# A change to a kernel

A Trainium2 kernel in Tile for eight cores. Each change is traced through the code before it is run; then its result is given, and at the end why.

## The inputs

From the reference program:

~~~python
D_MODEL = 1024
BATCH = 1
SEQ = 256
DEPTH = 2
CTX_LEN = 256
GRID_W = 64
Q_BLOCK = 128
ROPE_BASE = 10000.0
NORM_EPS = 1e-6
MLA_HEADS = 8
MLA_NOPE = 64
MLA_ROPE = 32
MLA_V = 64
Q_LORA = 256
KV_LORA = 128
MLA_WIDTH = MLA_HEADS * MLA_V
CONV_CH = 512
CONV_WIDTH = 31
DIFF_HEADS = 4
DIFF_HD = 64
DIFF_WIDTH = DIFF_HEADS * 2 * DIFF_HD
N_BRANCH = 3
IN_SPLITS = (Q_LORA, KV_LORA, MLA_ROPE, 2 * CONV_CH, DIFF_WIDTH, DIFF_WIDTH, DIFF_WIDTH, N_BRANCH * D_MODEL)
IN_COLS = Q_LORA + KV_LORA + MLA_ROPE + 2 * CONV_CH + 3 * DIFF_WIDTH + N_BRANCH * D_MODEL
N_GROUPS = 4
EXPERTS_PER_GROUP = 8
N_EXPERTS = N_GROUPS * EXPERTS_PER_GROUP
TOP_K_IN_GROUP = 2
EXPERT_FF = 256
kernel_name = 'hybrid_mla_conformer_diffattn_hmoe_block'
~~~

The reference program's inputs, by name, type and shape, before any split over the cores:

~~~text
x: bfloat16 [1, 256, 1024]
c: bfloat16 [1, 1024]
ctx: bfloat16 [1, 256, 1024]
c_ctx: bfloat16 [1024]
w_ada: bfloat16 [2, 1024, 6144]
b_ada: bfloat16 [2, 6144]
norm1_g: bfloat16 [2, 1024]
w_in: bfloat16 [2, 1024, 6048]
q_norm_g: bfloat16 [2, 256]
w_uq: bfloat16 [2, 256, 768]
kv_norm_g: bfloat16 [2, 128]
w_ukv: bfloat16 [2, 128, 1024]
conv_w: bfloat16 [2, 31, 512]
conv_b: bfloat16 [2, 512]
conv_ln_g: bfloat16 [2, 512]
conv_ln_b: bfloat16 [2, 512]
lam_q1: bfloat16 [2, 64]
lam_k1: bfloat16 [2, 64]
lam_q2: bfloat16 [2, 64]
lam_k2: bfloat16 [2, 64]
diff_subln_g: bfloat16 [2, 128]
w_o_mla: bfloat16 [2, 512, 1024]
w_o_conv: bfloat16 [2, 512, 1024]
w_o_diff: bfloat16 [2, 512, 1024]
w_out: bfloat16 [2, 1024, 1024]
norm2_g: bfloat16 [2, 1024]
w_rg: bfloat16 [2, 1024, 4]
b_rg: bfloat16 [2, 4]
w_re: bfloat16 [2, 1024, 32]
b_re: bfloat16 [2, 32]
w_gate: bfloat16 [2, 32, 1024, 256]
w_up: bfloat16 [2, 32, 1024, 256]
w_down: bfloat16 [2, 32, 256, 1024]
final_g: bfloat16 [1024]
~~~

## The kernel

This version passes the check below. Parts that the changes do not touch are left out, as marked.

~~~python
import math
import numpy as np
from concourse import mybir
import concourse.bass as bass
F32 = mybir.dt.float32
BF = mybir.dt.bfloat16
FH = mybir.dt.float16
I32 = mybir.dt.int32
ACT = mybir.ActivationFunctionType
ALU = mybir.AluOpType
AX = mybir.AxisListType
GROUPS = [list(range(8))]
EPS = 1e-6
HS = 1.0 / 16.0
BIG = 1000.0
CAP = (16, 12)
C_GLU, C_DQ, C_DK, C_DV, C_G = 416, 1440, 1952, 2464, 2976
def input_shard_spec():
    ax = ("core_a", "core_b", "hbm")
    return {
        "x": (None, ax, None),
        "ctx": (None, ax, None),
        "w_ada": (None, None, ax),
        "b_ada": (None, ax),
    }
# ... lines 26 to 29 left out
    def ang(rot):
        n = rot // 4
        inv = (np.float32(10000.0) ** (-np.arange(n, dtype=np.float32) / np.float32(n))).astype(np.float32)
        return np.concatenate([row[:, None] * inv, col[:, None] * inv], axis=-1).astype(np.float32)
# ... lines 34 to 50 left out
def kernel(tc, ins, outs):
    nc = tc.nc
    V, S, T, PL, SY = nc.vector, nc.scalar, nc.tensor, nc.gpsimd, nc.sync
# ... lines 54 to 62 left out
    with ExitStack() as st:
# ... lines 64 to 70 left out
        class _WK:
            def tile(self, shape, dt, name):
                n = int(np.prod(shape[1:])) * (4 if dt == F32 else 2)
                if n > 1024:
                    return fp_.tile(shape, dt, name=name, tag="f")
                return hp_.tile(shape, dt, name=name, tag="h")
        wk = _WK()
        def stream(shape, src, dep=None):
            t = wsp.tile(shape, BF, name="wst", tag="ws")
            after(SY.dma_start(out=t[:], in_=src), dep)
            return t
        one = st.enter_context(tc.sbuf_pool(name="one", bufs=1))
        sm = st.enter_context(tc.sbuf_pool(name="sm", bufs=2))
        psp = st.enter_context(tc.psum_pool(name="psp", bufs=4))
        psa = st.enter_context(tc.psum_pool(name="psa", bufs=2))
        def ps(shape, dt=F32, name="ps"):
            return psp.tile(shape, dt, name=name, tag="b")
        S.preload_act_table_set("natural_log_exp_and_others")
        def after(ins, dep):
            if dep is not None:
                tc.add_manual_dep(ins.ins, dep.ins.name, mybir.DependencyInfo(mybir.DependencyClass.Sync, mybir.DependencyReason.DATA), reason="paced load")
        def sigmoid(out, x):
            P = x.shape[0]
            V.tensor_scalar(out, x, -44.0, None, op0=ALU.max)
            S.activation(out, out, ACT.Exp, scale=-1.0)
            S.activation(out, out, ACT.Ln, bias=ones[0:P, 0:1])
            S.activation(out, out, ACT.Exp, scale=-1.0)
        def ordered_pe():
            return tc.manual_schedule(engines={mybir.EngineType.PE})
        def ordered():
            E = mybir.EngineType
            return tc.manual_schedule(engines={E.PE, E.DVE, E.Activation, E.Pool})
        def gather(dst, src, pattern):
            with tc.collective(replica_groups=GROUPS, shared_outs=[dst], sems=1) as cc:
                inc = cc.remote_dma_broadcast_einops(dst, src, remote_sem=cc.sems[0], repeat=pattern)
                cc.wait_inc(cc.sems[0], inc, acquire=[dst])
        def a2a(dst, src, pattern, sizes=None):
            with tc.collective(replica_groups=GROUPS, shared_outs=[dst], sems=1) as cc:
                inc = cc.remote_dma_broadcast_einops(dst, src, remote_sem=cc.sems[0], rearrange=pattern, sizes=sizes)
                cc.wait_inc(cc.sems[0], inc, acquire=[dst])
        xrow = wk.tile([64, 1024], BF, name="xrow")
        rows = cst.tile([128, 128], BF, name="rows")
        rowb = cst.tile([128, 128], BF, name="rowb")
        rows64 = cst.tile([64, 64], BF, name="rows64")
        identb = cst.tile([128, 128], BF, name="identb")
        ident = cst.tile([128, 128], F32, name="ident")
# ... lines 117 to 120 left out
        def addrows(eng, tile, key, ap, at, n, base=0):
            off[key] = base + at
            eng.dma_start(out=tile[at : at + n, :], in_=ap)
# ... lines 124 to 129 left out
        def load_ada(l, dep=None):
            wada[l] = [stream([128, 8, 256], ins["w_ada"][l][:, 256 * i : 256 * i + 256].rearrange("(k p) c -> p k c", p=128), dep) for i in range(3)]
# ... lines 132 to 135 left out
        identh = cst.tile([128, 128], FH, name="identh")
        V.tensor_copy(identh[:], identb[:])
        V.tensor_copy(ident[:], identb[:])
        ones = cst.tile([128, 128], F32, name="ones")
        V.memset(ones[:], 1.0)
        eps = cst.tile([128, 1], F32, name="eps")
        V.memset(eps[:], EPS)
        vec = cst.tile([128, 256], F32, name="vec")
        cs = cst.tile([128, 8, 2, 2], FH, name="cs")
        xT = cst.tile([128, 8, 64], F32, name="xT")
        def prologue():
# ... lines 147 to 150 left out
            cth = cst.tile([128, 16], F32, name="cth")
# ... lines 152 to 163 left out
        v64 = cst.tile([64, 64], F32, name="v64")
        nlam = cst.tile([128, 2], F32, name="nlam")
        def load_late():
            addrows(SY, rowb, "qn", ins["q_norm_g"].rearrange("l (k p) -> (l k) p", p=128), 0, 4, 128)
            addrows(SY, rowb, "kvn", ins["kv_norm_g"][:, :], 4, 2, 128)
            addrows(SY, rowb, "n2", ins["norm2_g"].rearrange("l (k p) -> (l k) p", p=128), 6, 16, 128)
            addrows(SY, rowb, "fin", ins["final_g"].rearrange("(k p) -> k p", p=128), 22, 8, 128)
            addrows(SY, rowb, "sub", ins["diff_subln_g"][:, :], 30, 2, 128)
            for i, k in enumerate(("conv_b", "conv_ln_g", "conv_ln_b")):
                SY.dma_start(out=rows64[i * 16 : (i + 1) * 16, :], in_=ins[k].rearrange("l (k p) -> (l k) p", p=64))
            for i, k in enumerate(("lam_q1", "lam_k1", "lam_q2", "lam_k2")):
                SY.dma_start(out=rows64[48 + 2 * i : 50 + 2 * i, :], in_=ins[k][:, :])
        def late_vectors():
# ... lines 177 to 182 left out
            lamp = cst.tile([64, 4], F32, name="lamp")
# ... lines 184 to 187 left out
            lame = cst.tile([128, 4], F32, name="lame")
# ... lines 189 to 192 left out
        ropet = cst.tile([112, 2, 256], F32, name="ropet")
        roped = ropet[0:64]
        ropea = ropet
        ropek = cst.tile([48, 2, 64], F32, name="ropek")
        disp = cst.tile([64, 112], F32, name="disp")
        finr = cst.tile([32, 1024], BF, name="finr")
        def load_tables(dep):
            after(SY.dma_start(out=finr[:], in_=ins["final_g"][:].unsqueeze(0).to_broadcast([32, 1024])), dep)
            after(SY.dma_start(out=roped, in_=roped_d[:, :, :]), dep)
            after(SY.dma_start(out=ropea[64:112], in_=ropea_d[:, :, :]), dep)
            after(SY.dma_start(out=disp[:], in_=disp_d[:, :]), dep)
        def rsqrt(out, ss, n):
            P = ss.shape[0]
            S.activation(out, ss, ACT.Ln, scale=1.0 / n, bias=eps[0:P])
            S.activation(out, out, ACT.Exp, scale=-0.5)
        def bc(ap, axis, shape):
            return ap.unsqueeze(axis).to_broadcast(shape)
        adai = {}
        def ada_mm(l):
            aps = ps([128, 6, 4])
            for j in range(6):
                for k in range(8):
                    T.matmul(aps[:, j, :], wada[l][j // 2][:, k, (j % 2) * 128 : (j % 2) * 128 + 128], cs[:, k, :, :], start=(k == 0), stop=(k == 7))
            return aps
        def ada_send(l, aps):
            asb = sm.tile([128, 6, 4], F32, name="asb")
            V.tensor_copy(asb[:], aps[:])
            own = sm.tile([128, 2, 6], F32, name="aown")
            for s in range(2):
                V.tensor_tensor(own[:, s, :], asb[:, :, s], asb[:, :, 2 + s], op=ALU.add)
                o = off["bada"] + l * 6
                V.tensor_tensor(own[:, s, :], own[:, s, :], vec[:, o : o + 6], op=ALU.add)
            allc = one.tile([128, 8, 12], F32, name=f"adag{l}")
            gather(allc[:], own[:].rearrange("p s j -> p (s j)"), "R p f -> S p R f")
            return allc
        def ada_recv(l, allc):
            ada = one.tile([128, 2, 48], F32, name=f"ada{l}")
# ... lines 230 to 233 left out
            def scale(nm, q, g):
                sc = one.tile([128, 2, 8], F32, name=f"sc{l}{nm}")
                gv = vec[:, off[g] + 8 * l : off[g] + 8 * l + 8]
                V.scalar_tensor_tensor(sc[:], av[:, :, q, :], 1.0, bc(gv, 1, [128, 2, 8]), op0=ALU.add, op1=ALU.mult)
                res["sc" + nm] = sc[:]
# ... lines 239 to 241 left out
            return res
        def kst(ap, ns):
            return ap[:, 0:ns, :].rearrange("p s k -> p k s").unsqueeze(3).to_broadcast([128, 8, ns, 32])
        def norm_stat(xt, n, between=lambda: None):
            sq = wk.tile([128, 8, n], F32, name="sq")
            S.activation(sq[:], xt, ACT.Square)
            between()
            sk = sm.tile([128, n], F32, name="sk")
            V.tensor_reduce(sk[:], sq[:].rearrange("p k t -> p t k"), axis=AX.X, op=ALU.add)
            sps = ps([128, n])
            T.matmul(sps[:], ones[:], sk[:], start=True, stop=True)
            r = sm.tile([128, n], F32, name="rn")
            rsqrt(r[:], sps[:], 1024)
            return r
        def norm_mod(xt, n, ns, sc, sh, r=None):
            h = wk.tile([128, 8, n], F32, name="h")
            hv = h[:].rearrange("p k (s j) -> p k s j", s=ns)
            def scaled():
                V.tensor_tensor(hv, xt.rearrange("p k (s j) -> p k s j", s=ns), kst(sc, ns), op=ALU.mult)
            if r is None:
                r = norm_stat(xt, n, scaled)
            else:
                scaled()
            V.tensor_tensor(h[:], h[:], bc(r[:], 1, [128, 8, n]), op=ALU.mult)
            V.tensor_tensor(hv, hv, kst(sh, ns), op=ALU.add)
            return h
        def split(hi, lo, src, eng=None):
            S.copy(hi, src)
            V.tensor_tensor(lo, src, hi, op=ALU.subtract)
        W = [dict(), dict()]
        krw = [cst.tile([128, 8, 48], BF, name="krw")] * 2
        uqw = [cst.tile([128, 2, 112], BF, name=f"uqw{l}") for l in range(2)]
        for t_ in krw[:1] + uqw:
            V.memset(t_[:], 0.0)
        def load_proj(l, part, dep=None):
# ... lines 277 to 279 left out
            def ld(out, in_):
                after(SY.dma_start(out=out, in_=in_), dep)
            if part == 0:
                w["s"] = wp.tile([128, 8, 416], BF, name="w_s")
# ... lines 284 to 287 left out
                cw = wp.tile([31, 128], BF, name="w_cv")
# ... lines 289 to 291 left out
            if part == 1:
                w["qk"] = wp.tile([128, 8, 128], BF, name="w_qk")
                ld(w["qk"][:, :, 0:64], kp(wi[:, bass.ds(pid * 64 + C_DQ, 64)]))
                ld(w["qk"][:, :, 64:128], kp(wi[:, bass.ds(pid * 64 + C_DK, 64)]))
                w["dv"] = wp.tile([128, 8, 128], BF, name="w_dv")
                ld(w["dv"][:], kp(wi[:, bass.ds((pid // 2) * 128 + C_DV, 128)]))
                w["glu"] = wp.tile([128, 8, 128], BF, name="w_glu")
                ld(w["glu"][:, :, 0:64], kp(wi[:, bass.ds(pid * 64 + C_GLU, 64)]))
                ld(w["glu"][:, :, 64:128], kp(wi[:, bass.ds(pid * 64 + (C_GLU + 512), 64)]))
            if part == 2:
# ... lines 302 to 305 left out
                w["ukv"] = wp.tile([128, 128], BF, name="w_ukv")
                ld(w["ukv"][:], ins["w_ukv"][l][:, bass.ds(pid * 128, 128)])
            if part == 3:
                w["gt"] = wp.tile([128, 8, 384], BF, name="w_gt")
                ld(w["gt"][:], kp(wi[:, bass.ds(pid * 384 + C_G, 384)]))
        def build_diag(l):
            w = W[l]
            cw = w["cw"]
            cps = ps([128, 32], BF)
            T.transpose(cps[:, 0:31], cw[:], identb[0:31, 0:31])
            cwt = wp.tile([128, 31], F32, name="cwt")
            V.tensor_copy(cwt[:], cps[:, 0:31])
            dg = wp.tile([128, 31, 128], BF, name="dg")
            for t in range(31):
                V.tensor_scalar(dg[:, t, :], identb[:], cwt[:, t : t + 1], None, op0=ALU.mult)
            w["dg"] = dg
        def load_o(l, lo, hi, dep=None):
            w = W[l]
            for n, k in list(enumerate(("w_o_conv", "w_o_conv", "w_o_mla", "w_o_mla", "w_o_diff", "w_o_diff")))[lo:hi]:
                for i in (n % 2,):
                    w.setdefault("o", []).append(stream([128, 2, 1024], ins[k][l][256 * i : 256 * i + 256].rearrange("(k p) c -> p k c", p=128), dep))
        def load_tail(l, dep=None):
            w = W[l]
            w["out"] = [stream([128, 2, 1024], ins["w_out"][l][256 * i : 256 * i + 256].rearrange("(k p) c -> p k c", p=128), dep) for i in range(4)]
            wr = wp.tile([128, 8, 36], BF, name="w_r")
            SY.dma_start(out=wr[:, :, 0:4], in_=ins["w_rg"][l].rearrange("(k p) c -> p k c", p=128))
            SY.dma_start(out=wr[:, :, 4:36], in_=ins["w_re"][l].rearrange("(k p) c -> p k c", p=128))
            w["r"] = wp.tile([128, 8, 36], F32, name="w_rf")
            S.copy(w["r"][:], wr[:])
            br = wp.tile([1, 36], BF, name="b_r")
            SY.dma_start(out=br[:, 0:4], in_=ins["b_rg"][l : l + 1, :])
            SY.dma_start(out=br[:, 4:36], in_=ins["b_re"][l : l + 1, :])
            w["br"] = wp.tile([1, 36], F32, name="b_rf")
            S.copy(w["br"][:], br[:])
        def load_moe(l, dep=None):
            w = W[l]
            w["g"], w["u"], w["d"] = [], [], []
            for e in range(4):
                w["g"].append(stream([128, 8, 256], ins["w_gate"][l][bass.ds(pid * 4 + e, 1)].rearrange("o (k p) c -> p (o k) c", p=128), dep))
                w["u"].append(stream([128, 8, 256], ins["w_up"][l][bass.ds(pid * 4 + e, 1)].rearrange("o (k p) c -> p (o k) c", p=128), dep))
            for e in range(4):
                w["d"].append(stream([128, 2, 1024], ins["w_down"][l][bass.ds(pid * 4 + e, 1)].rearrange("o (k p) c -> p (o k) c", p=128), dep))
        krown = cst.tile([128, 2, 4, 64], FH, name="cown0")
# ... lines 349 to 351 left out
        t2k = cst.tile([48, 64], F32, name="t2k")
        V.memset(t2k[:], 0.0)
        t2a = cst.tile([112, 256], F32, name="t2a")
        V.memset(t2a[:], 0.0)
        ovc = cst.tile([128, 128], F32, name="ovc")
        def overflow(l, ns, To, ovi, ov, h2, x1, ada):
            ovt = one.tile([128, 4096], F32, name="ovt", tag="g16")
            wb = ovt[:, 0:1536].bitcast(BF)
            zb = ovt[:, 2048:4096]
            za = [zb[0:To, 512 * q : 512 * q + 512] for q in range(2)]
            zo = zb[:, 1024 : 1024 + 8 * To].rearrange("p (k t) -> p k t", k=8)
            hh = zb[:, 1536 : 1536 + 8 * To].bitcast(FH).rearrange("p (a k t) -> p a k t", a=2, k=8)
            ho = ovc[:, 0:To]
            hs = ovc[:, 64 : 64 + To].bitcast(FH).rearrange("p (a t) -> p a t", a=2)
            _, (flag,) = nc.values_load_multi_w_load_instructions(ovi[0:1, 0:1], min_val=0, max_val=2048)
            with tc.If(flag > 0):
                split(hh[:, 0], hh[:, 1], h2[:])
                cnt = sm.tile([To, 1], F32, name="cnt")
                V.memset(cnt[:], 0.0)
                for t_ in za:
                    V.memset(t_, 0.0)
                with tc.For_i(0, 32) as i:
                    oh_ = sm.tile([To, 32], F32, name="oh_")
                    V.tensor_scalar(oh_[:], disp[0:To, 80:112], cnt[:], None, op0=ALU.is_equal)
                    V.tensor_tensor(oh_[:], oh_[:], ov[:], op=ALU.mult)
                    wc = sm.tile([To, 1], F32, name="wc")
                    V.tensor_reduce(wc[:], oh_[:], axis=AX.X, op=ALU.add)
                    V.tensor_scalar(cnt[:], cnt[:], 1.0, None, op0=ALU.add)
                    for f in range(2):
                        gu = []
                        for j, nm in enumerate(("w_gate", "w_up")):
                            wt = wb[:, 1024 * j : 1024 * j + 1024].rearrange("p (k c) -> p k c", k=8)
                            SY.dma_start(out=wt, in_=ins[nm][l][bass.ds(i, 1)][:, :, 128 * f : 128 * f + 128].rearrange("o (k p) c -> p (o k) c", p=128))
                            gu.append(wt)
                        wd = wb[:, 2048:3072]
                        SY.dma_start(out=wd, in_=ins["w_down"][l][bass.ds(i, 1)][:, 128 * f : 128 * f + 128, :].rearrange("o p c -> (o p) c"))
                        ap_ = ps([128, 2, To])
                        for j in range(2):
                            for n in range(16):
                                T.matmul(ap_[:, j, :], gu[j][:, n // 2, :], hh[:, n % 2, n // 2, :], start=(n == 0), stop=(n == 15))
                        sigmoid(ho, ap_[:, 0, :])
                        V.tensor_tensor(ho, ho, ap_[:, 0, :], op=ALU.mult)
                        V.scalar_tensor_tensor(ho, ho, HS, ap_[:, 1, :], op0=ALU.mult, op1=ALU.mult)
                        split(hs[:, 0], hs[:, 1], ho)
                        for q in range(2):
                            yp = ps([To, 512])
                            for a in range(2):
                                T.matmul(yp[:], hs[:, a, :], wd[:, 512 * q : 512 * q + 512], start=(a == 0), stop=(a == 1))
                            V.scalar_tensor_tensor(za[q], yp[:], wc[:], za[q], op0=ALU.mult, op1=ALU.add)
                zt = ps([128, 8, To])
                for k in range(8):
                    T.transpose(zt[:, k, :], za[k // 4][:, 128 * (k % 4) : 128 * (k % 4) + 128], ident[0:To, 0:To])
                V.tensor_tensor(zo.rearrange("p k (s j) -> p k s j", s=ns), zt[:].rearrange("p k (s j) -> p k s j", s=ns), kst(ada["g2"], ns), op=ALU.mult)
                V.tensor_tensor(x1[:], x1[:], zo, op=ALU.add)
        def front(xt, ada, r1):
            h = norm_mod(xt, 64, 2, ada["sc1"], ada["sh1"], r1)
            hown = wk.tile([128, 2, 8, 64], FH, name="hown")
            split(hown[:, 0], hown[:, 1], h[:])
            hG = one.tile([128, 2, 8, 8, 64], FH, name="hG", tag="g16")
            with tc.collective(replica_groups=GROUPS, shared_outs=[hG[:]], sems=2) as cc:
                incs = []
                for a in range(2):
                    incs.append(cc.remote_dma_broadcast_einops(hG[:, a].rearrange("p r k t -> p r (k t)"), hown[:, a].rearrange("p k t -> p (k t)"), remote_sem=cc.sems[a], repeat="R p f -> S p R f"))
                for a in range(2):
                    cc.wait_inc(cc.sems[a], incs[a], acquire=[hG[:, a]])
            return hown, hG
        def layer(l, xt, ada, hown, hG, after_g, after_qk, after_c, hook, hook1, hook1b, hook2):
# ... lines 419 to 428 left out
            csq = wk.tile([128, 3, 64], F32, name="csq")
# ... lines 430 to 434 left out
            rr = sm.tile([128, 128], F32, name="rr")
            rsqrt(rr[:, 0:64], ssp[:, 0, :], 256)
            rsqrt(rr[:, 64:128], ssp[:, 1, :], 128)
            cn = wk.tile([128, 4, 64], F32, name="cn")
# ... lines 439 to 449 left out
            cG = g8.tile([128, 8, 2, 4, 64], FH, name="cG", tag="g8")
# ... lines 451 to 455 left out
            def proj(out, wt, a, n):
                for k in range(8):
                    mm = T.matmul(out, wt[:, k, :], hG[:, a, :, k, 0:n], start=(a == 0 and k == 0), stop=(a == 1 and k == 7))
                return mm
            with ordered_pe():
# ... lines 461 to 466 left out
            sg = wk.tile([64, 8, To], F32, name="sg")
            sigmoid(sg[:], gps[64:128])
            uu = wk.tile([64, 8, To], F32, name="uu")
            V.tensor_tensor(uu[:], sg[:], gps[0:64], op=ALU.mult)
            after_qk(mqk)
            dq = wk.tile([64, 2, 256], F32, name="dq")
            dk = wk.tile([64, 2, 256], F32, name="dk")
            for dst, b in ((dq, 0), (dk, 64)):
                for s in range(2):
                    if s == 1 and dst is dq and l == 1:
                        continue
                    S.copy(dst[:, s, :].rearrange("p (r j) -> p r j", j=32), qkps[b : b + 64, :, 32 * s : 32 * s + 32])
                t2 = wk.tile([64, 256], F32, name="t2d")
                V.tensor_tensor(t2[32:64, :], dst[0:32, 0, :], roped[0:32, 1, :], op=ALU.mult)
# ... lines 481 to 483 left out
            dv = wk.tile([128, 4, 128], F32, name="dv")
            dvt = wk.tile([128, 2, 256], F32, name="dvt")
            for s in range(2):
                S.copy(dvt[:, s, :].rearrange("p (r j) -> p r j", j=32), dvp[:, :, 32 * s : 32 * s + 32])
            dvps = ps([128, 4, 128])
            for kt in range(4):
                T.transpose(dvps[:, kt, :], dvt[:].rearrange("p s t -> p (s t)")[:, 128 * kt : 128 * kt + 128], ident[:])
            V.tensor_copy(dv[:], dvps[:])
            qps = ps([112, 8, 64])
            for i in range(4):
                c, a = i // 2, i % 2
                mm = T.matmul(qps[:], w["uq"][:, c, :], cG[:, :, a, c, :], start=(i == 0), stop=(i == 3))
            kps = ps([128, 8, 64])
            for a in range(2):
                T.matmul(kps[:], w["ukv"][:], cG[:, :, a, 2, :], start=(a == 0), stop=(a == 1))
            if l == 0:
                after_c(mm)
            aq = wk.tile([112, 2, 256], F32, name="aq")
            ak = wk.tile([112, 2, 256], F32, name="ak")
            for s in range(ns):
                S.copy(aq[:, s, :].rearrange("p (r j) -> p r j", j=32), qps[:, :, 32 * s : 32 * s + 32])
            V.tensor_tensor(t2a[96:112, :], aq[64:80, 0, :], ropea[64:80, 1, :], op=ALU.mult)
            V.tensor_tensor(t2a[64:80, :], aq[96:112, 0, :], ropea[96:112, 1, :], op=ALU.mult)
            V.tensor_tensor(aq[64:112, 0, :], aq[64:112, 0, :], ropea[64:112, 0, :], op=ALU.mult)
            V.tensor_tensor(aq[64:112, 0, :], aq[64:112, 0, :], t2a[64:112, :], op=ALU.add)
            for s in range(2):
                S.copy(ak[0:64, s, :].rearrange("p (r j) -> p r j", j=32), kps[0:64, :, 32 * s : 32 * s + 32])
                V.tensor_tensor(ak[64:112, s, :].rearrange("p (r j) -> p r j", j=32), cG[0:48, :, 0, 3, 32 * s : 32 * s + 32], cG[0:48, :, 1, 3, 32 * s : 32 * s + 32], op=ALU.add)
            avt = wk.tile([128, 2, 256], F32, name="avt")
            for s in range(2):
                V.tensor_copy(avt[64:128, s, :].rearrange("p (r j) -> p r j", j=32), kps[64:128, :, 32 * s : 32 * s + 32])
            avps = ps([128, 4, 64])
            for kt in range(4):
                T.transpose(avps[:, kt, :], avt[64:128].rearrange("p s t -> p (s t)")[:, 128 * kt : 128 * kt + 128], ident[64:128, 64:128])
            av = wk.tile([128, 4, 64], F32, name="av")
            V.tensor_copy(av[:], avps[:])
            def scores(q, k, scale, s, i):
                k0 = 0 if s == 0 else 256
                nk = 512 - k0
                sp = psa.tile([128, 512], F32, name="sp", tag="sp")
                sc_mm[0:] = [T.matmul(sp[:, 0:nk], q[:, s, 128 * i : 128 * i + 128], k[:].rearrange("p s t -> p (s t)")[:, k0:512], start=True, stop=True)]
                mx = sm.tile([128, 1], F32, name="mx")
                V.tensor_reduce(mx[:], sp[:, 0:nk], axis=AX.X, op=ALU.max)
                V.tensor_scalar(mx[:], mx[:], -scale, None, op0=ALU.mult)
                pr = atp.tile([128, 512], F32, name="pr")
                rs = sm.tile([128, 1], F32, name="rs")
                S.activation(pr[:, 0:nk], sp[:, 0:nk], ACT.Exp, bias=mx[:], scale=scale, accum_out=rs[:])
                V.reciprocal(rs[:], rs[:])
                V.tensor_scalar(pr[:, 0:nk], pr[:, 0:nk], rs[:], None, op0=ALU.mult)
                return pr
            def mix(pr, v, d, s, i, dst):
                kts = list(range(0 if s == 0 else 2, 4))
                nn = len(kts)
                tp = psa.tile([128, 4, 128], F32, name="tp", tag="tp")
                for n in range(nn):
                    T.transpose(tp[:, n, :], pr[:, 128 * n : 128 * n + 128], ident[:])
                pt = atp.tile([128, 4, 128], F32, name="pt")
                (S.copy if i else V.tensor_copy)(pt[:, 0:nn, :], tp[:, 0:nn, :])
                op = ps([d, 128])
                for n, kt in enumerate(kts):
                    T.matmul(op[:], v[:, kt, :], pt[:, n, :], start=(n == 0), stop=(n == nn - 1))
                V.tensor_copy(dst[:, 4 * i : 4 * i + 4, 32 * s : 32 * s + 32], op[:].rearrange("p (r j) -> p r j", j=32))
            sbd = one.tile([128, 8, To], F32, name="sbd")
            sba = one.tile([64, 8, To], F32, name="sba")
            rbd = one.tile([128, 8, To], F32, name="rbd")
            rba = one.tile([64, 8, To], F32, name="rba")
            rbc = one.tile([64, 8, To], F32, name="rbc")
            def conv():
                up = one.tile([128, 2, 286], FH, name="upad")
                V.memset(up[:], 0.0)
                nt = 256 if l == 0 else 128
                if l == 0:
                    for s in range(2):
                        src = uu[:, :, 32 * s : 32 * s + 32]
                        hi = up[64 * s : 64 * s + 64, 0, 15:271].rearrange("p (r j) -> p r j", j=32)
                        lo = up[64 * s : 64 * s + 64, 1, 15:271].rearrange("p (r j) -> p r j", j=32)
                        V.tensor_copy(hi, src)
                        hi0 = hi
                        if s == 1:
                            h0 = wk.tile([64, 8, 32], FH, name="uh0")
                            V.tensor_copy(h0[:], src)
                            hi0 = h0[:]
                        V.tensor_tensor(lo, src, hi0, op=ALU.subtract)
                else:
                    uhl = wk.tile([64, 2, 256], FH, name="uhl")
                    src = uu[:, :, 0:32]
                    hi = uhl[:, 0, :].rearrange("p (r j) -> p r j", j=32)
                    lo = uhl[:, 1, :].rearrange("p (r j) -> p r j", j=32)
                    V.tensor_copy(hi, src)
                    V.tensor_tensor(lo, src, hi, op=ALU.subtract)
                    V.tensor_copy(up[0:64, :, 15:158], uhl[:, :, 0:143])
                    V.tensor_copy(up[64:128, :, 0:143], uhl[:, :, 113:256])
                vps = ps([128, 256])
                for t in range(31):
                    for a in range(2):
                        T.matmul(vps[:, 0:nt], w["dg"][:, t, :], up[:, a, t : t + nt], start=(t == 0 and a == 0), stop=(t == 30 and a == 1))
                sbc = one.tile([64, 8, To], F32, name="sbc")
                if l == 0:
                    for s in range(2):
                        S.activation(sbc[:, :, 32 * s : 32 * s + 32], vps[64 * s : 64 * s + 64, :].rearrange("p (r j) -> p r j", j=32), ACT.Copy)
                else:
                    for s in range(2):
                        S.activation(sbc[:, 4 * s : 4 * s + 4, :], vps[64 * s : 64 * s + 64, 0:128].rearrange("p (r j) -> p r j", j=32), ACT.Copy)
                a2a(rbc[:], sbc[:], "R p S f -> S p R f")
            sbg = g8.tile([128, 8, 3, To], F32, name="sbg", tag="g8")
            rbg = g8.tile([128, 8, 3, To], F32, name="rbg", tag="g8")
            def gate_chunk(c):
                gp = ps([128, 8, To])
                np_ = 2 if l == 0 else 1
                for i in range(8 * np_):
                    k, a = i // np_, i % np_
                    T.matmul(gp[:], w["gt"][:, k, 128 * c : 128 * c + 128], hG[:, a, :, k, 0:To], start=(i == 0), stop=(i == 8 * np_ - 1))
                gt = wk.tile([128, 8, To], F32, name="gt")
                V.tensor_scalar(gt[:], gp[:], -44.0, None, op0=ALU.max)
                S.activation(gt[:], gt[:], ACT.Exp, scale=-1.0)
                S.activation(gt[:], gt[:], ACT.Ln, bias=ones[:, 0:1])
                S.activation(sbg[:, :, c, :], gt[:], ACT.Exp, scale=-1.0)
            def conv_norm():
                bcv = lambda i: v64[:, 16 * i + 8 * l : 16 * i + 8 * l + 8].unsqueeze(2).to_broadcast([64, 8, To])
                cu = wk.tile([64, 8, To], F32, name="cu")
                V.tensor_tensor(cu[:], rbc[:], bcv(0), op=ALU.add)
                cq2 = wk.tile([64, 8, To], F32, name="cq2")
                S.activation(cq2[:], cu[:], ACT.Square)
                lnp = ps([64, 2, To])
                for r in range(8):
                    T.matmul(lnp[:, 0, :], ones[0:64, 0:64], cu[:, r, :], start=(r == 0), stop=(r == 7))
                for r in range(8):
                    T.matmul(lnp[:, 1, :], ones[0:64, 0:64], cq2[:, r, :], start=(r == 0), stop=(r == 7))
                mean = sm.tile([64, To], F32, name="mean")
                V.tensor_scalar(mean[:], lnp[:, 0, :], 1.0 / 512, None, op0=ALU.mult)
                m2 = sm.tile([64, To], F32, name="m2")
                V.tensor_tensor(m2[:], mean[:], mean[:], op=ALU.mult)
                var = sm.tile([64, To], F32, name="var")
                V.scalar_tensor_tensor(var[:], lnp[:, 1, :], 1.0 / 512, m2[:], op0=ALU.mult, op1=ALU.subtract)
                V.tensor_scalar(var[:], var[:], 0.0, None, op0=ALU.max)
                rl = sm.tile([64, To], F32, name="rl")
                rsqrt(rl[:], var[:], 1)
                V.tensor_tensor(cu[:], cu[:], bc(mean[:], 1, [64, 8, To]), op=ALU.subtract)
                V.tensor_tensor(cu[:], cu[:], bc(rl[:], 1, [64, 8, To]), op=ALU.mult)
                V.tensor_tensor(cu[:], cu[:], bcv(1), op=ALU.mult)
                V.tensor_tensor(cu[:], cu[:], bcv(2), op=ALU.add)
                ct = wk.tile([64, 8, To], F32, name="ct")
                sigmoid(ct[:], cu[:])
                V.tensor_tensor(ct[:], ct[:], cu[:], op=ALU.mult)
                return ct
# ... lines 629 to 637 left out
            def flush():
                (q, k, v, d, scale, s, i, dst), pr = pend.pop(0)
                mix(pr, v, d, s, i, dst)
                if s == ns - 1 and i == 1 and d == 128:
                    a2a(rbd[:], dst[:], "R p S f -> S p R f")
            ob = one.tile([128, 2, 12, To], FH, name="ob")
            def put(src, c0):
                hi0 = wk.tile([64, 8, To], FH, name="phi")
                V.tensor_copy(hi0[:], src)
                for b in range(2):
                    sv = src.rearrange("p (c b) t -> p c b t", b=2)[:, :, b, :]
                    hv = hi0[:].rearrange("p (c b) t -> p c b t", b=2)[:, :, b, :]
                    S.copy(ob[64 * b : 64 * b + 64, 0, c0 : c0 + 4, :], sv)
                    V.tensor_tensor(ob[64 * b : 64 * b + 64, 1, c0 : c0 + 4, :], sv, hv, op=ALU.subtract)
            def diff_post():
                dd = wk.tile([128, 4, To], F32, name="dd")
                rv = rbd[:].rearrange("p (h m) t -> p h m t", m=2)
                V.scalar_tensor_tensor(dd[:], rv[:, :, 1, :], nlam[:, l : l + 1], rv[:, :, 0, :], op0=ALU.mult, op1=ALU.add)
                d2 = wk.tile([128, 4, To], F32, name="d2")
# ... lines 657 to 659 left out
                rd = wk.tile([128, 4 * To], F32, name="rd")
                rsqrt(rd[:], dps[:], 128)
                sg_ = sm.tile([128, 1], F32, name="subg")
# ... lines 663 to 665 left out
            nj = len(jobs)
            g0, g1, g2 = (lambda c=c: gate_chunk(c) for c in range(3))
            norm = lambda: put(conv_norm()[:], 0)
            nop = lambda: None
            extra, then = ({2: conv, 3: g0, 5: g1, 6: g2}, {4: norm, 6: diff_post}) if l == 0 else ({1: g0, 2: g1, 3: g2}, {1: norm})
            if l == 1:
                conv()
            for n, jb in enumerate(jobs):
                q, k, v, d, scale, s, i, dst = jb
                pr = scores(q, k, scale, s, i)
                if l == 1 and n == nj - 1:
                    after_c(sc_mm[-1])
                pend.append((jb, pr))
                extra.get(n, nop)()
                if len(pend) > 1:
                    flush()
                then.get(n, nop)()
            flush()
            with tc.collective(replica_groups=GROUPS, shared_outs=[rba[:], rbg[:]], sems=2) as cc:
# ... lines 685 to 689 left out
            if l == 1:
                diff_post()
            tail_ = ordered()
            tail_.__enter__()
            yps = {}
            def branch(b):
                yps[b] = ps([128, 8, To])
                for m in range(8):
                    for i in range(8):
                        c, a = i // 2, i % 2
                        T.matmul(yps[b][:, m, :], w["o"][2 * b + c // 2][:, c % 2, 128 * m : 128 * m + 128], ob[:, a, 4 * b + c, :], start=(i == 0), stop=(i == 7))
# ... lines 701 to 705 left out
            yb = wk.tile([128, 8, To], F32, name="yb")
            yt = [wk.tile([128, 8, To], F32, name="yt") for _ in range(2)]
# ... lines 708 to 711 left out
            yh = wk.tile([128, 2, 8, To], FH, name="yh")
# ... lines 713 to 723 left out
            x1 = one.tile([128, 8, To], F32, name="x1")
            x1v = x1[:].rearrange("p k (s j) -> p k s j", s=ns)
            V.tensor_tensor(x1v, op_[:].rearrange("p k (s j) -> p k s j", s=ns), kst(ada["g1"], ns), op=ALU.mult)
            V.tensor_tensor(x1[:], x1[:], xt[:, :, 0:To], op=ALU.add)
            h2 = norm_mod(x1[:], To, ns, ada["sc2"], ada["sh2"])
            C = CAP[l]
            NA = 2 if l == 0 else 1
# ... lines 731 to 734 left out
            lg = sm.tile([To, 36], F32, name="lg")
            V.tensor_copy(lg[:], lp[:])
            hook1b()
            h2t = [wk.tile([To, 1024], FH, name=f"h2t{a}") for a in range(NA)]
# ... lines 739 to 745 left out
            gm = sm.tile([To, 1], F32, name="gm")
            V.tensor_reduce(gm[:], lg[:, 0:4], axis=AX.X, op=ALU.max)
            oh = sm.tile([To, 4], F32, name="oh")
            V.tensor_scalar(oh[:], lg[:, 0:4], gm[:], None, op0=ALU.is_ge)
            V.tensor_scalar(oh[:], oh[:], 1.0, 1.0e30, op0=ALU.subtract, op1=ALU.mult)
            em = sm.tile([To, 32], F32, name="em")
            V.tensor_tensor(em[:].rearrange("p (g e) -> p g e", g=4), lg[:, 4:36].rearrange("p (g e) -> p g e", g=4), oh[:].unsqueeze(2).to_broadcast([To, 4, 8]), op=ALU.add)
            m8 = sm.tile([To, 8], F32, name="m8")
            V.max(m8[:], em[:])
            nm1 = sm.tile([To, 1], F32, name="nm1")
            V.tensor_scalar(nm1[:], m8[:, 0:1], -1.0, None, op0=ALU.mult)
            mk = sm.tile([To, 32], F32, name="mk")
# ... lines 758 to 760 left out
            pm = sm.tile([To, 32], F32, name="pm")
            V.scalar_tensor_tensor(pm[:], mk[:], -BIG, pos[:], op0=ALU.mult, op1=ALU.add)
            G = wk.tile([To, 32, C], FH, name="G")
# ... lines 764 to 766 left out
            rx = one.tile([128, 2, 8, 4 * NA, 4 * C], FH, name="rx", tag="g16")
# ... lines 768 to 770 left out
            for hf in range(2):
                sbx = g8.tile([128, 8, 4 * NA, 4 * C], FH, name="sbx", tag="g8")
# ... lines 773 to 779 left out
            for hf in range(2):
                cc.wait_inc(cc.sems[hf], rxs[hf], acquire=[rx[:, hf]])
            rx_cc.__exit__(None, None, None)
            ngm = sm.tile([To, 1], F32, name="ngm")
            V.tensor_scalar(ngm[:], gm[:], -1.0, None, op0=ALU.mult)
            ge = sm.tile([To, 4], F32, name="ge")
            gs = sm.tile([To, 1], F32, name="gs")
            S.activation(ge[:], lg[:, 0:4], ACT.Exp, bias=ngm[:], accum_out=gs[:])
            ee = sm.tile([To, 32], F32, name="ee")
            S.activation(ee[:], em[:], ACT.Exp, bias=nm1[:])
            V.scalar_tensor_tensor(ee[:], em[:], m8[:, 1:2], ee[:], op0=ALU.is_ge, op1=ALU.mult)
            es = sm.tile([To, 1], F32, name="es")
# ... lines 792 to 794 left out
            cb = sm.tile([To, 32], F32, name="cb")
            V.tensor_scalar(cb[:], ee[:], es[:], 1.0 / HS, op0=ALU.mult, op1=ALU.mult)
            cbh = sm.tile([To, 32, 2], FH, name="cbh")
            V.tensor_copy(cbh[:, :, 0], cb[:])
            V.tensor_tensor(cbh[:, :, 1], cb[:], cbh[:, :, 0], op=ALU.subtract)
            def hidden(out, x, u):
                sigmoid(out, x)
                V.tensor_tensor(out, out, x, op=ALU.mult)
                V.scalar_tensor_tensor(out, out, HS, u, op0=ALU.mult, op1=ALU.mult)
            rby, hids, sbys, gups, pace = [], {}, {}, {}, []
            def gu_half(e, hf):
                if hf == 0:
                    gups[e] = ps([128, 4, 8 * C])
                for j in range(4):
                    wt = w["g" if j < 2 else "u"][e]
                    for i in range(4 * NA):
                        k, a = i // NA, i % NA
                        mm_ = T.matmul(gups[e][:, j, :], wt[:, 4 * hf + k, 128 * (j % 2) : 128 * (j % 2) + 128], rx[:, hf, :, i, C * e : C * e + C], start=(hf == 0 and j == 0 and i == 0), stop=(hf == 1 and j == 3 and i == 4 * NA - 1))
                return mm_
            def gate_up(e, mid=lambda: None):
                if e > 0:
                    gu_half(e, 0)
                gu_half(e, 1)
                mid()
                ap_ = gups[e]
                hid = wk.tile([128, NA, 2, 8 * C], FH, name="hid")
                hf_ = wk.tile([128, 2, 8 * C], F32, name="hf_")
                hidden(hf_[:], ap_[:, 0:2, :], ap_[:, 2:4, :])
                S.copy(hid[:, 0], hf_[:])
                if NA == 2:
                    V.tensor_tensor(hid[:, 1], hf_[:], hid[:, 0], op=ALU.subtract)
                hids[e] = hid
            def down(e):
                if e % 2 == 0:
                    sbys[e // 2] = g8.tile([8 * C, 2, NA, 1024], FH, name="sby", tag="g8")
                sby, hid = sbys[e // 2], hids[e]
                for q in range(2):
                    yp = ps([8 * C, 512])
                    for i in range(2 * NA):
                        f, a = i // NA, i % NA
                        T.matmul(yp[:], hid[:, a, f, :], w["d"][e][:, f, 512 * q : 512 * q + 512], start=(i == 0), stop=(i == 2 * NA - 1))
                    yv = sby[:, e % 2, :, 512 * q : 512 * q + 512]
                    if l == 1:
                        V.scalar_tensor_tensor(yv[:, 0], yp[:], csl[:, e : e + 1], gr[:, 512 * q : 512 * q + 512], op0=ALU.mult, op1=ALU.mult)
                    else:
                        S.activation(yv[:, 0], yp[:], ACT.Identity, scale=csl[:, e : e + 1])
                    if NA == 2:
                        V.scalar_tensor_tensor(yv[:, 1], yp[:], csl[:, e : e + 1], yv[:, 0], op0=ALU.mult, op1=ALU.subtract)
                if e % 2 == 1:
                    rb = g8.tile([8 * C, 2, NA, 1024], FH, name="rby", tag="g8")
                    a2a(rb[:].rearrange("p e a d -> p (e a d)"), sby[:].rearrange("p e a d -> p (e a d)"), "R (S c) f -> S (R c) f", {"c": C})
                    rby.append(rb)
            pace.append(gu_half(0, 0))
            csp = ps([C, 32, 2])
            for e in range(32):
                T.matmul(csp[:, e, :], G[:, e, :], cbh[:, e, :], start=True, stop=True)
            cso = sm.tile([C, 32], F32, name="cso")
            V.tensor_reduce(cso[:], csp[:], axis=AX.X, op=ALU.add)
            csl = sm.tile([8 * C, 4], F32, name="csl")
            a2a(csl[:], cso[:], "R c (S e) -> S (R c) e", {"e": 4})
            Gp = wk.tile([To, 4, 8, C], FH, name="Gp")
            V.tensor_copy(Gp[:].rearrange("p e r c -> p r e c"), G[:].rearrange("p (r e) c -> p r e c", e=4))
            gtp = ps([8 * C, 4, To], FH)
            for e in range(4):
                T.transpose(gtp[:, e, :], Gp[:, e].rearrange("p r c -> p (r c)"), identh[0:To, 0:To])
            GT = wk.tile([8 * C, 4, To], FH, name="GT")
            V.tensor_copy(GT[:], gtp[:])
            ov = sm.tile([To, 32], F32, name="ov")
            V.scalar_tensor_tensor(ov[:], pos[:], float(C), mk[:], op0=ALU.is_ge, op1=ALU.mult)
            ovn = sm.tile([To, 1], F32, name="ovn")
            V.tensor_reduce(ovn[:], ov[:], axis=AX.X, op=ALU.add)
            V.tensor_tensor(ov[:], ov[:], cb[:], op=ALU.mult)
            ovp = ps([1, 1])
            T.matmul(ovp[:], ovn[:], ones[0:To, 0:1], start=True, stop=True)
            ovi = sm.tile([1, 1], I32, name="ovi")
            V.tensor_copy(ovi[:], ovp[:])
            tail_.__exit__(None, None, None)
            if l == 1:
                with tc.manual_schedule(engines={mybir.EngineType.PE}):
                    for f_, e in ((gate_up, 0), (gate_up, 1), (gate_up, 2), (down, 0)):
                        f_(e)
                    gate_up(3, lambda: overflow(l, ns, To, ovi, ov, h2, x1, ada))
                    down(1)
                zq = [ps([32, 512]) for _ in range(2)]
                def combine(hf):
                    for q in range(2):
                        for e in range(2):
                            T.matmul(zq[q][:], GT[:, 2 * hf + e, :], rby[hf][:, e, 0, 512 * q : 512 * q + 512], start=False, stop=(hf == 1 and e == 1))
                with tc.manual_schedule(engines={mybir.EngineType.PE}):
                    for k in range(8):
                        T.matmul(zq[k // 4][:, 128 * (k % 4) : 128 * (k % 4) + 128], x1[:, k, :], ident[:], start=(k % 4 == 0), stop=False)
                    down(2)
                    down(3)
                    combine(0)
                    combine(1)
                return zq
            with tc.manual_schedule(engines={mybir.EngineType.PE}):
                for f_, e in ((gate_up, 0), (gate_up, 1), (gate_up, 2), (down, 0), (gate_up, 3), (down, 1), (down, 2), (down, 3)):
                    f_(e)
            hook2(pace)
            overflow(l, ns, To, ovi, ov, h2, x1, ada)
            zp = ps([128, 8, To])
            for hf in range(2):
                for m in range(8):
                    for i in range(2 * NA):
                        e, a = i // NA, i % NA
                        T.matmul(zp[:, m, :], rby[hf][:, e, a, 128 * m : 128 * m + 128], GT[:, 2 * hf + e, :], start=(hf == 0 and m == 0 and i == 0), stop=(hf == 1 and m == 7 and i == 2 * NA - 1))
            z = wk.tile([128, 8, To], F32, name="z")
            zv = z[:].rearrange("p k (s j) -> p k s j", s=ns)
            V.tensor_tensor(zv, zp[:].rearrange("p k (s j) -> p k s j", s=ns), kst(ada["g2"], ns), op=ALU.mult)
            x2 = one.tile([128, 8, To], F32, name=f"x2_{l}")
            V.tensor_tensor(x2[:], z[:], x1[:], op=ALU.add)
            return x2
        SY.dma_start(out=ropek[:], in_=ropek_d[bass.ds(pid, 1)].rearrange("o p a t -> (o p) a t"))
# ... lines 909 to 920 left out
        def after_c0(dep):
            load_proj(0, 3, dep)
            load_o(0, 0, 6, dep)
            load_tail(0, dep)
            load_ada(1, dep)
            load_moe(0, dep)
        M1 = 8 * CAP[1]
        gr = one.tile([M1, 1024], FH, name="gr")
        res1 = []
        def hook2(pace):
            for p in range(4):
                load_proj(1, p, pace[0])
            load_o(1, 0, 4)
            build_diag(1)
            res1.append(ada_recv(1, own1[1]))
            for q in range(2):
                tq = ps([M1, 512])
                for k in range(4):
                    T.matmul(tq[:, 128 * k : 128 * k + 128], res1[0]["g2"][:, 0, 4 * q + k : 4 * q + k + 1].to_broadcast([128, M1]), ident[:], start=True, stop=True)
                S.copy(gr[:, 512 * q : 512 * q + 512], tq[:])
# ... lines 941 to 944 left out
        def after_c1(dep):
            load_moe(1, dep)
        def after_qk1(dep):
            load_o(1, 4, 6, dep)
            load_tail(1, dep)
        zq = layer(1, x2[:], ada1, hown, hG, lambda: None, after_qk1, after_c1, lambda: None, lambda: None, lambda: None, lambda p: None)
        fs = sm.tile([32, 2], F32, name="fs")
        fo = wk.tile([32, 1024], BF, name="fo")
        for q in range(2):
            fq = wk.tile([32, 512], F32, name="fq")
            S.activation(fq[:], zq[q][:], ACT.Square, accum_out=fs[:, q : q + 1])
        r = sm.tile([32, 1], F32, name="rf")
# ... lines 957 to 961 left out
        fG = one.tile([32, 8, 1024], BF, name="fG", tag="g16")
# ... lines 963 to 965 left out
~~~

## The check

Each version is built for the chip and then run in the instruction-level simulator with its race detector on. The run must end, and the outputs must be finite and agree with the reference within bounds. A version can fail by a data race, a semaphore race, a deadlock, NaN or inf, wrong values, a read of memory that it has not written, or a refusal by the build. The simulator fills memory that was never written with NaN and refuses most reads of bytes that still belong to an earlier tile. Tile gives a tile its slot at its first write; tiles of one tag take their slots in the order in which the code first writes them, while other ready work may be reordered; a deadlock over slots is found when the kernel is built.

## Change 1, to the kernel above

~~~diff
--- before.py
+++ after.py
@@ -468,6 +468,29 @@
             sigmoid(sg[:], gps[64:128])
             uu = wk.tile([64, 8, To], F32, name="uu")
             V.tensor_tensor(uu[:], sg[:], gps[0:64], op=ALU.mult)
+            up = one.tile([128, 2, 286], FH, name="upad")
+            V.memset(up[:], 0.0)
+            if l == 0:
+                for s in range(2):
+                    src = uu[:, :, 32 * s : 32 * s + 32]
+                    hi = up[64 * s : 64 * s + 64, 0, 15:271].rearrange("p (r j) -> p r j", j=32)
+                    lo = up[64 * s : 64 * s + 64, 1, 15:271].rearrange("p (r j) -> p r j", j=32)
+                    S.copy(hi, src)
+                    hi0 = hi
+                    if s == 1:
+                        h0 = wk.tile([64, 8, 32], FH, name="uh0")
+                        V.tensor_copy(h0[:], src)
+                        hi0 = h0[:]
+                    V.tensor_tensor(lo, src, hi0, op=ALU.subtract)
+            else:
+                uhl = wk.tile([64, 2, 256], FH, name="uhl")
+                src = uu[:, :, 0:32]
+                hi = uhl[:, 0, :].rearrange("p (r j) -> p r j", j=32)
+                lo = uhl[:, 1, :].rearrange("p (r j) -> p r j", j=32)
+                S.copy(hi, src)
+                V.tensor_tensor(lo, src, hi, op=ALU.subtract)
+                S.copy(up[0:64, :, 15:158], uhl[:, :, 0:143])
+                S.copy(up[64:128, :, 0:143], uhl[:, :, 113:256])
             after_qk(mqk)
             dq = wk.tile([64, 2, 256], F32, name="dq")
             dk = wk.tile([64, 2, 256], F32, name="dk")
@@ -511,7 +534,7 @@
                 V.tensor_tensor(ak[64:112, s, :].rearrange("p (r j) -> p r j", j=32), cG[0:48, :, 0, 3, 32 * s : 32 * s + 32], cG[0:48, :, 1, 3, 32 * s : 32 * s + 32], op=ALU.add)
             avt = wk.tile([128, 2, 256], F32, name="avt")
             for s in range(2):
-                V.tensor_copy(avt[64:128, s, :].rearrange("p (r j) -> p r j", j=32), kps[64:128, :, 32 * s : 32 * s + 32])
+                S.copy(avt[64:128, s, :].rearrange("p (r j) -> p r j", j=32), kps[64:128, :, 32 * s : 32 * s + 32])
             avps = ps([128, 4, 64])
             for kt in range(4):
                 T.transpose(avps[:, kt, :], avt[64:128].rearrange("p s t -> p (s t)")[:, 128 * kt : 128 * kt + 128], ident[64:128, 64:128])
@@ -549,30 +572,7 @@
             rba = one.tile([64, 8, To], F32, name="rba")
             rbc = one.tile([64, 8, To], F32, name="rbc")
             def conv():
-                up = one.tile([128, 2, 286], FH, name="upad")
-                V.memset(up[:], 0.0)
                 nt = 256 if l == 0 else 128
-                if l == 0:
-                    for s in range(2):
-                        src = uu[:, :, 32 * s : 32 * s + 32]
-                        hi = up[64 * s : 64 * s + 64, 0, 15:271].rearrange("p (r j) -> p r j", j=32)
-                        lo = up[64 * s : 64 * s + 64, 1, 15:271].rearrange("p (r j) -> p r j", j=32)
-                        V.tensor_copy(hi, src)
-                        hi0 = hi
-                        if s == 1:
-                            h0 = wk.tile([64, 8, 32], FH, name="uh0")
-                            V.tensor_copy(h0[:], src)
-                            hi0 = h0[:]
-                        V.tensor_tensor(lo, src, hi0, op=ALU.subtract)
-                else:
-                    uhl = wk.tile([64, 2, 256], FH, name="uhl")
-                    src = uu[:, :, 0:32]
-                    hi = uhl[:, 0, :].rearrange("p (r j) -> p r j", j=32)
-                    lo = uhl[:, 1, :].rearrange("p (r j) -> p r j", j=32)
-                    V.tensor_copy(hi, src)
-                    V.tensor_tensor(lo, src, hi, op=ALU.subtract)
-                    V.tensor_copy(up[0:64, :, 15:158], uhl[:, :, 0:143])
-                    V.tensor_copy(up[64:128, :, 0:143], uhl[:, :, 113:256])
                 vps = ps([128, 256])
                 for t in range(31):
                     for a in range(2):
@@ -667,7 +667,7 @@
             g0, g1, g2 = (lambda c=c: gate_chunk(c) for c in range(3))
             norm = lambda: put(conv_norm()[:], 0)
             nop = lambda: None
-            extra, then = ({2: conv, 3: g0, 5: g1, 6: g2}, {4: norm, 6: diff_post}) if l == 0 else ({1: g0, 2: g1, 3: g2}, {1: norm})
+            extra, then = ({2: conv, 3: g0, 5: g1, 6: g2}, {4: norm, 6: diff_post}) if l == 0 else ({1: g0, 2: g1, 3: g2}, {2: norm})
             if l == 1:
                 conv()
             for n, jb in enumerate(jobs):
@@ -811,11 +811,10 @@
                         k, a = i // NA, i % NA
                         mm_ = T.matmul(gups[e][:, j, :], wt[:, 4 * hf + k, 128 * (j % 2) : 128 * (j % 2) + 128], rx[:, hf, :, i, C * e : C * e + C], start=(hf == 0 and j == 0 and i == 0), stop=(hf == 1 and j == 3 and i == 4 * NA - 1))
                 return mm_
-            def gate_up(e, mid=lambda: None):
+            def gate_up(e):
                 if e > 0:
                     gu_half(e, 0)
                 gu_half(e, 1)
-                mid()
                 ap_ = gups[e]
                 hid = wk.tile([128, NA, 2, 8 * C], FH, name="hid")
                 hf_ = wk.tile([128, 2, 8 * C], F32, name="hf_")
@@ -871,21 +870,18 @@
             tail_.__exit__(None, None, None)
             if l == 1:
                 with tc.manual_schedule(engines={mybir.EngineType.PE}):
-                    for f_, e in ((gate_up, 0), (gate_up, 1), (gate_up, 2), (down, 0)):
+                    for f_, e in ((gate_up, 0), (gate_up, 1), (gate_up, 2), (down, 0), (gate_up, 3), (down, 1), (down, 2), (down, 3)):
                         f_(e)
-                    gate_up(3, lambda: overflow(l, ns, To, ovi, ov, h2, x1, ada))
-                    down(1)
                 zq = [ps([32, 512]) for _ in range(2)]
                 def combine(hf):
                     for q in range(2):
                         for e in range(2):
-                            T.matmul(zq[q][:], GT[:, 2 * hf + e, :], rby[hf][:, e, 0, 512 * q : 512 * q + 512], start=False, stop=(hf == 1 and e == 1))
+                            T.matmul(zq[q][:], GT[:, 2 * hf + e, :], rby[hf][:, e, 0, 512 * q : 512 * q + 512], start=(hf == 0 and e == 0), stop=(hf == 1 and e == 1))
                 with tc.manual_schedule(engines={mybir.EngineType.PE}):
+                    combine(0)
+                    overflow(l, ns, To, ovi, ov, h2, x1, ada)
                     for k in range(8):
-                        T.matmul(zq[k // 4][:, 128 * (k % 4) : 128 * (k % 4) + 128], x1[:, k, :], ident[:], start=(k % 4 == 0), stop=False)
-                    down(2)
-                    down(3)
-                    combine(0)
+                        T.matmul(zq[k // 4][:, 128 * (k % 4) : 128 * (k % 4) + 128], x1[:, k, :], ident[:], start=False, stop=False)
                     combine(1)
                 return zq
             with tc.manual_schedule(engines={mybir.EngineType.PE}):
~~~

### Trace

1. Hunks in order.
 - Hunk 1 builds `up` (tag `upad`, `one`, bufs=1), `uh0` and `uhl` right after `uu`. The `hi` writes, and for l=1 the two moves into `up`, go from VectorE to ScalarE.
 - Hunk 2 moves the `avt` evacuation of `kps[64:128]` to ScalarE.
 - Hunk 3 removes the build from `conv`, which now reads `up` by closure.
 - Hunk 4 moves `norm` in layer 1 from n=1 to n=2.
 - Hunk 5 drops `mid` from `gate_up`.
 - Hunk 6 (l=1) runs all four `down` before `zq`. `combine(0)` opens the `zq` banks, then comes `overflow`, then the x1 matmuls with `start=False`, then `combine(1)`.

2. Hunk 1, bytes of `up`. For l=0, `V.memset(up[:], 0.0)` covers 128x2x286. For s=0, `hi` is partitions 0-63, plane 0, columns 15..270; `lo` is plane 1. For s=1 the same on partitions 64-127. Taps read `up[:, a, t : t + 256]`: t=0 reads 0..255, t=15 reads 15..270, t=30 reads 30..285. All 286 columns exist and the margins are zero. For l=1, `up[0:64, :, 15:158]` takes 143 columns from 0:143, and `up[64:128, :, 0:143]` takes 143 from 113:256. With nt=128, t=30 reads up to 157. Every byte read is written.

3. Can the s=1 difference use a differing rounding, since `S.copy(hi, src)` is ScalarE and `V.tensor_copy(h0[:], src)` is VectorE? Both convert fp32 to fp16. A one-unit disagreement would put an error near fp16 precision into hi+lo. `put` already stores `S.copy(ob...)` as the high part while subtracting a `V.tensor_copy` result. The Trainium skill does not say that the two engines round alike, but even a disagreement would be one fp16 unit on exact ties or the like. The risk to the bound is small, not nil.

4. Are the operands legal? `S.copy(up[64:128, :, 0:143], uhl[:, :, 113:256])` reads partitions 0-63 and writes 64-127. The printed `S.activation(sbc..., vps[64 * s : ...])` already crosses from 64 to 0 on this engine. Outputs are SBUF, so the PSUM narrow-write rule is not met. The two SBUF inputs of `V.tensor_tensor(lo, src, hi0...)` all start at partition 0. Copy sits in every activation set, so no table changes.

5. Does memset on VectorE precede the ScalarE writes? They overlap in `up`, and Tile tracks that write-after-write and emits the semaphore. The same holds for `uhl`: ScalarE writes plane 0, VectorE reads it and writes plane 1, and ScalarE then copies both. In layer 1 `upad` has one slot. Its memset waits for layer 0's conv matmuls, which depend on nothing in layer 1.

6. Names. The hunk binds `src`, `hi`, `lo`, `hi0`, `h0`, `up` in `layer`. Later nested functions bind their own `src` or `hi0` (`put` has its parameter). No printed later line rebinds `up`, so `conv` sees this tile in both calls. Lines 629-637 are left out.

7. Tags. For l=0, `uu` is 8x64x4=2048 bytes, tag f, and now dies before `dq` instead of at `conv` (n=2). `uh0` is 512 bytes, tag h, short-lived. For l=1, `uu` is 1024 bytes and `uhl` 1024, both tag h, both done early. Holds only shorten here.

8. Hunk 2: `avt` has no PSUM output; ScalarE may read fp32 PSUM, and partitions 64-127 map to 64-127. The bank `kps` is now read by ScalarE for both `ak` and `avt`, so no pair of two reading engines remains on it in the printed lines. `T.transpose` reads `avt` afterwards, with a tracked dependency.

9. Hunk 4: does n=2 exist for l=1? The key 3 (`g2`) in `extra` was needed for all three gate columns of `sbg`, so there are at least four jobs and n=2 occurs. At n=2: scores, `g1`, flush of job 1, then `norm`. `rbc` was sent by `conv()` before the loop. `ob` columns 0..3 are written before the tail's `branch` reads them.

10. Hunk 6, accumulation. For q=0, `combine(0)` at e=0 has start=True with a [32,512] fp32 output, 2048 bytes, one full bank, quadrant 0. That clears and then sets all 512 columns. At e=1 it adds. The x1 matmul for k=0 adds to columns 0..127, k=3 to 384..511, k=4 to `zq[1]` columns 0..127, k=7 to its 384..511. Then `combine(1)` adds e=0 and e=1, with stop at the end. One start per bank, before every add. `zq[0]` and `zq[1]` are separate tiles, hence separate banks. The sum is hf0 + x1 + hf1, as before.

11. Is the overflow contribution kept? `overflow` ends with `V.tensor_tensor(x1[:], x1[:], zo, op=ALU.add)` and the x1 matmuls follow in code, so they read the updated value. With flag 0 the value is plain x1. `combine` reads `GT` and `rby`, which `overflow` does not write.

12. PSUM slots during `overflow`. `psp` has four; `zq` holds two, with the open sums. In the loop `ap_` takes one and `yp` the other. `ap_` ends at `V.scalar_tensor_tensor(ho...)`, before the `yp` matmuls need `hs`. For q=1 a slot is free or freed by the `za` update. At f=1 the cycle repeats; `zt` comes last. Would strict rotation hit a pinned `zq`? Tile takes slots from a free pool, and previously `gups[3]` stayed pinned through the same loop, its six tiles per trip passing it. Two free slots suffice.

13. Slots of tag h. `h2` (1024 bytes for l=1) now stays live through `gate_up(3)`. Printed h tiles live at gate_up 2 before, counted in code order: `h2`, `GT`, `hid0`, `hid1`, `hid2`, `hf_`: six. At gate_up 3 now, counted in code order, after down(0) frees `hid0`: `h2`, `GT`, `hid1`, `hid2`, `hid3`, `hf_`: six. The peak is unchanged; the pool's bufs is left out.

14. Tag `g16` (bufs=1): `ovt` needs `rx` free. The last `rx` read is `gu_half(3, 1)`, earlier on PE. `fG` comes after. No cycle.

15. Can `combine(0)` stall ahead of the If? `rby[0]` needs every core's down(1) send, and both sends are issued before any core's `overflow`. A core inside the 32-trip loop therefore withholds no send its peers need. `rby[1]` may land during the If; `combine(1)` waits for it through `wait_inc(... acquire=[dst])`. The PE order is code order in both blocks, and down(2), down(3) no longer compete with `zq` for banks.

16. Removed `mid`: the default call did nothing for other experts, and no caller passes it now.

17. Weighing: no fault follows from the printed lines. The riskiest new access is the x1 add with `start=False` into `zq` after the If; it is closed by `start=(hf == 0 and e == 0)` on a full-bank output and by the two spare banks. Residual doubt lies in slot counts and builder ordering around the If. The forecast is a pass.

Verdict before the run: it passes the check (chance of passing: 79 in 100).

### Result

The version deadlocked.

~~~text
concourse.bass_interp.DeadlockException: Deadlock detected!
Tile ps_3686 (needed by I-3658, BassTileConditionalBlock from kernel.py::367) is waiting for a slot of tag 'b' of pool 'psp' (bufs=4); only 2 of that tag's slots are held (by ps_3635, ps_3636), but this control-flow block can't start until as many are free as its body uses.
If the tiles on a line above must be live at the same time, raise bufs= for their tag or give some of them another tag.
Core 0, ins I-3798, InstMatmult from kernel.py::884 deadlocked waiting for instruction I-3797, InstTensorTensor from kernel.py::405 to complete in instruction I-3798
Core 0, ins I-3798, InstMatmult from kernel.py::884 deadlocked waiting for instruction I-3658, BassTileConditionalBlock from kernel.py::367 to start in instruction I-3798
Core 0, ins I-3799, InstMatmult from kernel.py::884 deadlocked waiting for instruction I-3797, InstTensorTensor from kernel.py::405 to complete in instruction I-3799
Core 0, ins I-3799, InstMatmult from kernel.py::884 deadlocked waiting for instruction I-3798, InstMatmult from kernel.py::884 to start in instruction I-3799
Core 0, ins I-3800, InstMatmult from kernel.py::884 deadlocked waiting for instruction I-3798, InstMatmult from kernel.py::884 to start in instruction I-3800
Core 0, ins I-3801, InstMatmult from kernel.py::884 deadlocked waiting for instruct
~~~

## Trying a fix

The message says that the block at line 367, the If of `overflow`, cannot start: `ps_3635` and `ps_3636`, the two `zq` tiles, hold two of the four slots of tag 'b', and the body needs more than the two left. Before the change `gups[3]` was held there and the block still started, so it needs exactly three. Moving `combine(0)` ahead of `overflow` set this off. `zq` is freed only after the matmuls of line 884, I-3798 onward, which wait for the x1 add I-3797 (line 405) inside the block: a cycle. The message is cut there. A repair needs both banks outside tag 'b'. All eight banks are allotted, but the two of tag `sp` are idle after attention. They keep `combine(0)` before the If. Layer 0 opens `zp` after its `overflow`.

~~~diff
--- before.py
+++ after.py
@@ -873,5 +873,5 @@
                     for f_, e in ((gate_up, 0), (gate_up, 1), (gate_up, 2), (down, 0), (gate_up, 3), (down, 1), (down, 2), (down, 3)):
                         f_(e)
-                zq = [ps([32, 512]) for _ in range(2)]
+                zq = [psa.tile([32, 512], F32, name="zq", tag="sp") for _ in range(2)]
                 def combine(hf):
                     for q in range(2):
~~~

With `zq` in tag `sp`, no slot of tag 'b' is pinned across the If, so its three can come free. Each `zq` tile fills one 2 KiB bank, the size of `sp`, so PSUM does not grow. All score tiles are read before the tail, so both slots free up. What remains is a left-out user of `sp`, or a fault that the build stop hid, such as a value or race in the moved `up` writes. Neither shows in print. Chance of passing: 84 in 100.

The patched version passed the check.

The run confirms that with `zq` out of tag `b` the block can start and the rest of the change passes the check; the patched version was not run on a chip. The patch cures the fault and gives up no part of the change. "exactly three" is not shown: `gups[3]` may be freed before the block starts, so the body may use three or all four. Nor is it shown that `A repair needs both banks outside tag 'b'`: if the body uses three, moving one `zq` tile out would leave enough, and opening `zq` behind `overflow`, as before the change, would also break the cycle.

## Why change 1 failed

Here the conditional block could start only when tag 'b' had as many free slots as its whole body uses; the rule is the message's own. Before the change, layer 1 allocated `zq` after `overflow` in the code, and its first writes were the `x1` matmuls, which depend on the block. The two tiles therefore took their slots behind it, and that order protected these lines.

On a chip. The build stops while the instructions are being ordered, so no program exists and nothing reaches a chip.

The trace in hindsight. Step 12 asked the right question and closed it wrongly. It counted live banks inside the loop and ended `Two free slots suffice`. It assumed that the If takes its slots one at a time as the body runs, though nothing in the printed code says so. The message shows that the slots must be free before the block starts.

Its comparison was also weak: `gups[3]` pins one slot, which leaves three free, not two. Nor must that slot be held, since `hidden` depends on nothing inside the block and may be scheduled before it. The kernel before the change therefore never showed the block starting with two free slots.

The printed code showed the danger: two `b` tiles kept open across a block that draws on `b`, with their closing matmuls dependent on that block's `x1`. Step 14's `No cycle` covered only tag `g16`. Step 17 repeated the error of step 12 when it took the access to be closed by `the two spare banks`. Step 15 claims too much with `both sends are issued before any core's`: nothing printed orders one core's second send before another core's block. That played no part in this deadlock. Step 10's accumulation order stands and is kept by the patched version.

To carry over. When a change leaves tiles live across a `tc.If` whose body does not use them, compare the slots left in their tag with what the whole block body uses of that tag, needed free at the start, and check whether the tiles' release depends on the block.
